# A change to a kernel

A Trainium2 kernel in Tile for eight cores. Each change is traced through the code before it is run; then its result is given, and at the end why.

## The inputs

From the reference program:

~~~python
D_MODEL = 1024
BATCH = 1
SEQ = 1024
DEPTH = 1
CHUNK = 64
D_MIX = D_MODEL
SB_HEADS = 8
SB_HEAD_DIM = 64
D_SB = SB_HEADS * SB_HEAD_DIM
CONV_GROUPS = 8
D_CONV = D_MIX - D_SB
CONV_WIDTH = 3
Q_BLOCK = 128
D_IN_PROJ = 3 * D_SB + 3 * D_CONV
PEER_HEADS = 8
N_KEYS = 128
N_EXPERTS = N_KEYS * N_KEYS
D_KEY = 256
D_HALF = D_KEY // 2
TOPK_HALF = 16
TOPK = 16
TOKEN_BLOCK = 128
EPS = 1e-6
kernel_name = "hymba_stickbreak_shortconv_peer_block"
_drawn_inputs = setup_float32
def setup_float32(seed: int = 0) -> dict:
    key = jax.random.key(0)
    ks = jax.random.split(key, 16)
    f32 = jnp.float32
    def gain(k, n):
        return (1.0 + 0.02 * jax.random.normal(k, (DEPTH, n))).astype(f32)
    return {
        "x": jax.random.normal(ks[0], (BATCH, SEQ, D_MODEL), f32),
        "norm1_g": gain(ks[1], D_MODEL),
        "w_in": jax.random.normal(ks[2], (DEPTH, D_MODEL, D_IN_PROJ), f32) * D_MODEL ** -0.5,
        "q_norm_g": gain(ks[3], SB_HEAD_DIM),
        "k_norm_g": gain(ks[4], SB_HEAD_DIM),
        "conv_w": jax.random.normal(ks[5], (DEPTH, CONV_WIDTH, D_CONV), f32) * CONV_WIDTH ** -0.5,
        "sb_out_g": gain(ks[6], D_SB),
        "conv_out_g": gain(ks[7], D_CONV),
        "w_out": jax.random.normal(ks[8], (DEPTH, D_MIX, D_MODEL), f32) * D_MIX ** -0.5,
        "norm2_g": gain(ks[9], D_MODEL),
        "peer_w_q": jax.random.normal(ks[10], (DEPTH, D_MODEL, PEER_HEADS * D_KEY), f32) * D_MODEL ** -0.5,
        "peer_sub_keys": jax.random.normal(ks[11], (DEPTH, 2, N_KEYS, D_HALF), f32) * D_HALF ** -0.5,
        "peer_u": jax.random.normal(ks[12], (DEPTH, N_EXPERTS, D_MODEL), f32) * D_MODEL ** -0.5,
        "peer_v": jax.random.normal(ks[13], (DEPTH, N_EXPERTS, D_MODEL), f32) * 0.5,
    }
def setup_float32(seed=0):
    import zlib
    import numpy as np
    out = dict(_drawn_inputs(seed))
    spreads = {}
    factors = {'q_norm_g': 11.161,
     'k_norm_g': 15.521,
     'conv_out_g': 2.81,
     'sb_out_g': 5.178,
     'norm2_g': 3.55}
    for name, (base, spread) in spreads.items():
        noise = np.random.default_rng([zlib.crc32(name.encode()), seed]).standard_normal(out[name].shape)
        drawn = base * np.exp(spread * noise) if base else spread * noise
        out[name] = __import__('jax').numpy.asarray(drawn.astype(out[name].dtype))
    for name, factor in factors.items():
        out[name] = (out[name] * factor).astype(out[name].dtype)
    return out
def setup_inputs():
    return {k: jnp.asarray(v).astype(jnp.bfloat16) for k, v in setup_float32(0).items()}
~~~

## The kernel

This version passes the check below.

~~~python
from concourse import mybir, bass
AF = mybir.ActivationFunctionType
OP = mybir.AluOpType
AX = mybir.AxisListType
BF = mybir.dt.bfloat16
F16 = mybir.dt.float16
F32 = mybir.dt.float32
I32 = mybir.dt.int32
GROUPS = [list(range(8))]
EPS = 1e-6
KB = 1024
NH = 2
TH = 512
TO = 64
BIG = 1.0e30
def input_shard_spec():
    cores = ("core_a", "core_b", "hbm")
    return {"peer_u": (None, cores, None), "peer_v": (None, cores, None)}
def kernel(tc, ins, outs):
    nc = tc.nc
    pid = nc.sync.partition_id()
    pida = nc.scalar.partition_id()
    x = ins["x"][0]
    out = outs[0][0]
    E = mybir.EngineType
    big_cm = tc.sbuf_pool(name="big", bufs=1)
    nrm_cm = tc.sbuf_pool(name="nrm", bufs=1)
    ps_cm = tc.psum_pool(name="ps", bufs=8)
    with big_cm as big, nrm_cm as nrm, ps_cm as psp:
        def bt(shape, dt, off, name):
            return big.tile(shape, dt, name=name, offset=off)
        turn = {}
        def rt(shape, dt, offs, name):
            turn[name] = turn.get(name, -1) + 1
            return bt(shape, dt, offs[turn[name] % len(offs)], name)
        def ps(shape=(128, 512), dt=F32, name="b", tag="b"):
            return psp.tile(list(shape), dt, name=name, tag=tag, bufs=3 if tag == "u" else 5)
        def bcast(dst, src, **kw):
            with tc.collective(replica_groups=GROUPS, shared_outs=[dst], sems=1) as cc:
                (r,) = cc.sems
                inc = cc.remote_dma_broadcast_einops(dst, src, remote_sem=r, **kw)
                cc.wait_inc(r, inc, acquire=[dst])
        ones = nrm.tile([128, 128], BF, name="ones")
        nc.vector.memset(ones[:], 1.0)
        idb = nrm.tile([128, 128], BF, name="idb")
        nc.gpsimd.affine_select(out=idb[:], in_=ones[:], pattern=[[1, 128]], base=0,
                                channel_multiplier=-1, compare_op=OP.is_equal, fill=0.0)
        g1t = nrm.tile([8, 128], BF, name="g1t")
        xT = bt([128, 8, 1024], BF, 112 * KB, "xT")
        wraw = bt([128, 6, 8, 64], BF, 144 * KB, "wraw")
        wi = ins["w_in"][0].rearrange("(a p) (g c) -> p a g c", p=128, g=6)
        def load_x(n, d):
            nc.sync.dma_start_transpose(out=xT[:, d:d + 2, n * 512:(n + 1) * 512], in_=x[n * 512:(n + 1) * 512, d * 128:(d + 2) * 128])
        def load_w(i, eng, reg):
            eng.dma_start(out=wraw[:, i], in_=wi[:, :, i, bass.ds(reg * 64, 64)])
        for i in range(2):
            load_w(i, nc.scalar, pida)
        for i in range(4):
            load_x(0, 2 * i)
        for i in range(2, 6):
            load_w(i, nc.sync, pid)
        nc.gpsimd.dma_start(out=g1t[:], in_=ins["norm1_g"][0].rearrange("(a p) -> a p", p=128))
        pidp = nc.gpsimd.partition_id()
        gt = nrm.tile([31, 128], BF, name="gt")
        nc.vector.memset(gt[:], 0.0)
        nc.gpsimd.dma_start(out=gt[16:17, 0:64], in_=ins["q_norm_g"][:, :])
        nc.gpsimd.dma_start(out=gt[17:18, 0:64], in_=ins["k_norm_g"][:, :])
        nc.gpsimd.dma_start(out=gt[28:31, 0:64], in_=ins["conv_w"][0][:, bass.ds(pidp * 64, 64)])
        nc.gpsimd.dma_start(out=gt[0:8, :], in_=ins["norm2_g"][0].rearrange("(a p) -> a p", p=128))
        nc.gpsimd.dma_start(out=gt[8:16, 0:64], in_=ins["sb_out_g"][0].rearrange("(a p) -> a p", p=64))
        nc.gpsimd.dma_start(out=gt[8:16, 64:128], in_=ins["conv_out_g"][0].rearrange("(a p) -> a p", p=64))
        for d in range(0, 8, 2):
            load_x(1, d)
        UT = [bt([128, 8, 1024], BF, 16 * KB * e, f"UT{e}") for e in range(2)]
        def load_u(e, half, d):
            r = half * 512
            nc.sync.dma_start_transpose(out=UT[e][:, d:d + 4, r:r + 512],
                                        in_=ins["peer_u"][0][e * 1024 + r:e * 1024 + r + 512, d * 128:(d + 4) * 128])
        wout = bt([128, 8, 1024], BF, 32 * KB, "wout")
        kT = nrm.tile([128, 2, 128], BF, name="keysT")
        xoT = [bt([128, 8, TO], BF, (144 + h) * KB, f"xoT{h}") for h in range(NH)]
        def load_own(h):
            if h == 0:
                nc.sync.dma_start(out=xoT[0][:], in_=xT[:, :, bass.ds(pid * TO, TO)])
            else:
                nc.sync.dma_start(out=xoT[1][:, :, 0:48], in_=xT[:, :, bass.ds(pid * 48 + TH, 48)])
                nc.sync.dma_start(out=xoT[1][:, :, 48:64], in_=xT[:, :, bass.ds(pid * 16 + TH + 384, 16)])
        load_own(0)
        def load_wout(d):
            for half in range(2):
                nc.sync.dma_start(out=wout[half * 64:half * 64 + 64, :, d * 128:(d + 2) * 128],
                                  in_=ins["w_out"][0][half * 512:(half + 1) * 512, d * 128:(d + 2) * 128].rearrange("(r p) d -> p r d", p=64))
        for d in range(0, 8, 2):
            load_wout(d)
        load_own(1)
        wq = nrm.tile([128, 8, 256], BF, name="wq")
        nc.sync.dma_start(out=wq[:], in_=ins["peer_w_q"][0].rearrange("(a p) c -> p a c", p=128)[:, :, bass.ds(pid * 256, 256)])
        blk = nrm.tile([128, 128], BF, name="blk")
        nc.vector.memset(blk[:], 0.0)
        nc.vector.memset(blk[0:64, 0:64], 1.0)
        nc.vector.memset(blk[64:128, 64:128], 1.0)
        tri = nrm.tile([128, 128], BF, name="tri")
        nc.gpsimd.affine_select(out=tri[:], in_=ones[:], pattern=[[-1, 128]], base=0,
                                channel_multiplier=1, compare_op=OP.is_gt, fill=0.0)
        hid = nrm.tile([128, 128], BF, name="hid")
        nc.gpsimd.tensor_tensor(hid[:], tri[:], idb[:], op=OP.add)
        nc.gpsimd.tensor_scalar(hid[:], hid[:], -BIG, None, op0=OP.mult)
        idf = nrm.tile([128, 128], F32, name="idf")
        nc.gpsimd.tensor_copy(idf[:], idb[:])
        iot = nrm.tile([128, 128], I32, name="iot")
        nc.gpsimd.iota(iot[:], pattern=[[1, 128]], base=0, channel_multiplier=0)
        iotc = nrm.tile([128, 50], I32, name="iotc")
        segs = []
        off = 0
        for a in range(8):
            nb = 16 // (a + 1)
            segs.append((a, off, nb))
            nc.gpsimd.iota(iotc[:, off:off + nb], pattern=[[1, nb]], base=a * 16, channel_multiplier=0)
            off += nb
        nc.gpsimd.iota(iotc[:, off:off + 8], pattern=[[16, 8]], base=8 * 16, channel_multiplier=0)
        tail_off = off
        iotm = nrm.tile([128, 128, 16], BF, name="iotm")
        nc.gpsimd.tensor_copy(iotm[:], iot[:].unsqueeze(2).to_broadcast([128, 128, 16]))
        win = nrm.tile([64, 240], BF, name="win")
        sel = nrm.tile([64, 128], BF, name="sel")
        def make_sel():
            nc.gpsimd.memset(win[:], 1.0)
            for b in (0, 32):
                w = win[b:b + 32]
                nc.gpsimd.affine_select(out=w, in_=w, pattern=[[1, 240]], base=-96,
                                        channel_multiplier=-1, compare_op=OP.is_equal, fill=0.0)
                nc.gpsimd.affine_select(out=w, in_=w, pattern=[[0, 240]], base=-15,
                                        channel_multiplier=1, compare_op=OP.is_gt, fill=0.0)
            nc.sync.dma_start(out=sel[:], in_=win[:, bass.ds(112 - pid * 16, 128)])
        epsc = nrm.tile([128, 1], F32, name="epsc")
        nc.vector.memset(epsc[:], EPS)
        pre = nrm.tile([128, 1], F32, name="pre")
        nc.scalar.activation(pre[:], epsc[:], AF.Sqrt)
        warm = ps(name="warm", tag="u")
        N2 = [slice(0, 512), slice(512, 1024)]
        pj = [[None, None] for _ in range(3)]
        pcs = ps([128, 2, 4, 4], F32, name="pc")
        pc = [pcs[:, 0], pcs[:, 1]]
        wg = [bt([128, 8, 128], F16, (153 + 2 * g) * KB, f"wg{g}") for g in range(3)]
        sq = [bt([128, 1024], BF, (80 + 2 * d) * KB, f"sq{d}") for d in range(8)]
        g1c = nrm.tile([128, 8], F32, name="g1c")
        gc = nrm.tile([128, 31], F32, name="gc")
        gqk = nrm.tile([128, 1], F32, name="gqk")
        def project_one(n, d, g):
            if pj[g][n] is None:
                pj[g][n] = ps(name=f"pj{g}{n}", tag="b" if n == 0 else "u")
            nc.tensor.matmul(pj[g][n][:], wg[g][:, d, :], xT[:, d, N2[n]], start=(d == 0), stop=(d == 7))
        def project(n, d):
            for g in range(3):
                project_one(n, d, g)
        def column_squares(n):
            ds = (1, 3, 5, 6, 7) if n == 0 else range(8)
            for j in range(4):
                for d in ds:
                    c = n * 512 + j * 128
                    nc.tensor.matmul(pc[n][:, j, 0:1], sq[d][:, c:c + 128], ones[:, 0:1], start=(d == ds[0]), stop=(d == 7))
        def square_x(n, d, eng=None):
            (eng or nc.vector).tensor_tensor(sq[d][:, N2[n]], xT[:, d, N2[n]], xT[:, d, N2[n]], op=OP.mult)
        def scale_w(i):
            nc.vector.tensor_tensor(wg[i // 2][:, :, (i % 2) * 64:(i % 2) * 64 + 64], wraw[:, i],
                                    g1c[:].unsqueeze(2).to_broadcast([128, 8, 64]), op=OP.mult)
        def keep_warm(k, warm=warm):
            warm = warm or ps(name="warm", tag="u")
            for _ in range(k):
                nc.tensor.matmul(warm[:], ones[:], ones[:, 0:1].to_broadcast([128, 512]), start=True, stop=True)
        def load_phase():
            keep_warm(10)
            g1p = ps([128, 8], BF, "g1p", "b")
            nc.tensor.transpose(g1p[:], g1t[:], idb[0:8, 0:8])
            keep_warm(8)
            square_x(0, 0)
            square_x(0, 1)
            square_x(0, 2)
            nc.vector.tensor_copy(g1c[:], g1p[:])
            scale_w(0)
            square_x(0, 3)
            scale_w(1)
            for b in range(2):
                nc.vector.tensor_tensor(sq[2 * b + 1][:, 0:512], sq[2 * b + 1][:, 0:512], sq[2 * b][:, 0:512], op=OP.add)
            for d in (4, 5):
                square_x(0, d)
            nc.vector.tensor_tensor(sq[5][:, 0:512], sq[5][:, 0:512], sq[4][:, 0:512], op=OP.add)
            for d in range(8):
                project_one(0, d, 0)
            for d in (6, 7):
                nc.scalar.activation(sq[d][:, N2[0]], xT[:, d, N2[0]], AF.Square)
        def gains():
            gp = ps([128, 31], BF, "gp")
            nc.tensor.transpose(gp[:], gt[:], idb[0:31, 0:31])
            nc.vector.tensor_copy(gc[:], gp[:])
            nc.vector.scalar_tensor_tensor(gqk[0:64], gc[0:64, 16:17], 8.0, gc[0:64, 17:18], op0=OP.mult, op1=OP.mult)
        taps = nrm.tile([128, 3, 64], F16, name="taps")
        def make_taps():
            for w in range(3):
                nc.gpsimd.tensor_scalar(taps[0:64, w], idb[0:64, 0:64], gc[0:64, 28 + w:29 + w], None, op0=OP.mult)
        def rsqrt(dst, xin, tmp):
            nc.vector.tensor_scalar(dst.bitcast(I32), xin.bitcast(I32), -0.5, float(0x5f3759df), op0=OP.mult, op1=OP.add)
            for _ in range(2):
                nc.vector.scalar_tensor_tensor(tmp, dst, -0.5, xin, op0=OP.mult, op1=OP.mult)
                nc.vector.tensor_tensor(tmp, tmp, dst, op=OP.mult)
                nc.vector.scalar_tensor_tensor(dst, tmp, 1.5, dst, op0=OP.add, op1=OP.mult)
        H = slice(64, 128)
        L = slice(0, 64)
        f = []
        for n in range(2):
            o4 = 48 * KB + 8 * KB * n
            f.append(dict(
                sqk=bt([128, 512], BF, (182 + n) * KB, f"sqk{n}"),
                rr=nrm.tile([128, 3, 4], F32, name=f"rr{n}"),
                rk=nrm.tile([128, 4], F32, name=f"rk{n}"),
                wide=bt([128, 4, 2, 64], F32, o4, f"wide{n}"),
                c0=bt([64, 512], F32, o4, f"c0{n}"),
                qf=bt([64, 512], F32, o4 + 2 * KB, f"qf{n}"),
                iv=bt([64, 512], F32, o4 + 4 * KB, f"iv{n}"),
                iv2=bt([64, 512], F32, o4 + 6 * KB, f"ivq{n}"),
                q=bt([64, 512], F16, (176 + n) * KB, f"qT{n}"),
                k=bt([64, 512], F16, (178 + n) * KB, f"kN{n}"),
                vx=bt([128, 512], BF, (180 + n) * KB, f"vx{n}"),
                bc=bt([128, 512], BF, (150 + n) * KB, f"bc{n}"),
                v=bt([128, 4, 64], BF, 72 * KB + 512 * n, f"vs{n}"),
                u0=bt([128, 512], F32, 160 * KB + 8 * KB * n, f"u0{n}"),
                u=bt([128, 514], F16, 162 * KB + 8 * KB * n, f"uu{n}"),
                mixed=bt([128, TH], BF, (73 + n) * KB, f"mixed{n}")))
        mixed = [f[n]["mixed"] for n in range(2)]
        def squares(n):
            t = f[n]
            nc.scalar.activation(t["sqk"][:], pj[0][n][:], AF.Square)
        def pc_squares(n):
            t = f[n]
            for j in range(4):
                nc.tensor.matmul(pc[n][:, j, 1:3], t["sqk"][:, j * 128:(j + 1) * 128], blk[:, 0:128:64], start=True, stop=True)
        def evac_k(n):
            nc.scalar.copy(f[n]["k"][:], pj[0][n][H])
        def evac_x(n):
            if n == 0:
                nc.vector.tensor_copy(f[n]["vx"][:], pj[1][n][:])
            else:
                nc.scalar.copy(f[n]["vx"][:], pj[1][n][:])
        def evac_b(n):
            nc.scalar.copy(f[n]["bc"][:], pj[2][n][:])
        def conv_iv(n):
            nc.gpsimd.tensor_tensor(f[n]["iv2"][:], f[n]["iv"][:], f[n]["iv"][:], op=OP.mult)
        def conv_u(n):
            if n == 0:
                nc.vector.tensor_tensor(f[n]["u0"][L], f[n]["vx"][H], pj[2][n][H], op=OP.mult)
            else:
                nc.gpsimd.tensor_tensor(f[n]["u0"][L], f[n]["vx"][H], f[n]["bc"][H], op=OP.mult)
        def evac_q(n):
            nc.scalar.activation(f[n]["qf"][:], pj[0][n][L], AF.Identity, scale=gqk[L])
        def norms(n, inside=lambda: None):
            t = f[n]
            rr = t["rr"]
            nc.vector.tensor_scalar(rr[:, 0], pc[n][:, :, 0], 1.0 / 1024, EPS, op0=OP.mult, op1=OP.add)
            for i in (1, 2):
                nc.vector.scalar_tensor_tensor(rr[:, i], rr[:, 0], 64 * EPS, pc[n][:, :, i], op0=OP.mult, op1=OP.add)
            inside()
            nc.scalar.activation(rr[:], rr[:], AF.Sqrt)
            nc.vector.reciprocal(rr[:], rr[:])
            if n == 0:
                nc.scalar.activation(pre[:], epsc[:], AF.Softplus)
        def spread(n):
            t = f[n]
            rr = t["rr"]
            if n == 1:
                terms = nrm.tile([128, 2, 2, 4], BF, name="terms")
                nc.vector.tensor_copy(terms[:, 0], rr[:, 0:2])
                nc.vector.tensor_tensor(terms[:, 1], rr[:, 0:2], terms[:, 0], op=OP.subtract)
                t["terms"] = [bt([128, 4, 2, 64], BF, (56 + b) * KB, f"term{b}") for b in range(2)]
                for b in range(2):
                    nc.vector.tensor_copy(t["terms"][b][:], terms[:, b].rearrange("p i j -> p j i").unsqueeze(3).to_broadcast([128, 4, 2, 64]))
            else:
                nc.vector.tensor_copy(t["wide"][:], rr[:, 0:2].rearrange("p i j -> p j i").unsqueeze(3).to_broadcast([128, 4, 2, 64]))
            nc.vector.tensor_scalar(t["rk"][:], rr[:, 2], -1.0, None, op0=OP.mult)
        def row_spread(n, js=range(4)):
            t = f[n]
            wide = t["wide"]
            if 0 in js:
                t["row"] = ps(name="row", tag="u" if n == 0 else "b")
            row = t["row"]
            for j in js:
                if n == 1:
                    for b in range(2):
                        nc.tensor.matmul(row[:, j * 128:(j + 1) * 128], t["terms"][b][:, j].rearrange("p i c -> p (i c)"), idb[:],
                                         start=(b == 0), stop=(b == 1))
                    continue
                nc.tensor.matmul(row[:, j * 128:(j + 1) * 128], wide[:, j].rearrange("p i c -> p (i c)"), idf[:], start=True, stop=True)
        def scaled_q(n):
            t = f[n]
            nc.vector.tensor_tensor(t["q"][:], t["qf"][:], t["row"][H], op=OP.mult)
        def scaled_iv(n):
            t = f[n]
            if n == 0:
                nc.scalar.copy(t["iv"][:], t["row"][L])
            else:
                nc.vector.tensor_copy(t["iv"][:], t["row"][L])
        def transpose_v(n):
            t = f[n]
            vp = ps([128, 4, 64], BF, "vp", "b" if n == 0 else "u")
            for j in range(4):
                nc.tensor.transpose(vp[:, j, :], t["vx"][L, j * 128:(j + 1) * 128], idb[0:64, 0:64])
            return vp
        def evac_v(n):
            t = f[n]
            vp = transpose_v(n)
            nc.vector.tensor_tensor(t["v"][:], vp[:], t["rr"][:, 0].unsqueeze(2).to_broadcast([128, 4, 64]), op=OP.mult)
        def conv_a(n):
            t = f[n]
            u = t["u"]
            if n == 0:
                nc.vector.memset(u[L, 0:2], 0.0)
            else:
                nc.gpsimd.tensor_copy(u[L, 0:2], f[0]["u"][L, 512:514])
            e = nc.vector if n == 0 else nc.gpsimd
            e.tensor_tensor(u[L, 2:514], t["u0"][L], t["iv2"][:], op=OP.mult)
        def conv_mm(n):
            t = f[n]
            cv = ps(name="cv")
            for w in range(3):
                nc.tensor.matmul(cv[L, :], taps[L, w], t["u"][L, w:512 + w], start=(w == 0), stop=(w == 2))
            t["cv"] = cv
        def conv_c(n):
            t = f[n]
            if n == 0:
                nc.vector.tensor_tensor(t["c0"][:], pj[2][n][L], t["iv"][:], op=OP.mult)
            else:
                nc.gpsimd.tensor_tensor(t["c0"][:], t["bc"][L], t["iv"][:], op=OP.mult)
        def conv_out(n):
            t = f[n]
            nc.vector.tensor_tensor(t["mixed"][H, :], t["cv"][L, :], t["c0"][:], op=OP.mult)
        l2 = [bt([128, 512], F32, (96 + 2 * j) * KB, f"l2{j}") for j in range(8)]
        at = [dict(S=None, z={}, cols={}, a={}, o=None) for _ in range(2)]
        def att_z(q, j):
            A = at[q]
            c0 = max(0, 128 * j - 512 * q)
            N = 512 - c0
            A["cols"][j] = (c0, N)
            diag = j >= 4 * q
            z = ps(name="z", tag="u" if q == 0 and j in (1, 2) or q == 1 and j == 0 else "b")
            nc.tensor.matmul(z[:, :N], f[j // 4]["k"][:, (j % 4) * 128:(j % 4) * 128 + 128], f[q]["q"][:, c0:512],
                             start=True, stop=not diag)
            if diag:
                nc.tensor.matmul(z[:, 0:128], idb[:], hid[:], start=False, stop=True)
            A["z"][j] = z
        def att_sp(q, j):
            A = at[q]
            c0, N = A["cols"][j]
            z = A["z"][j]
            sp = rt([128, 512], F16, [128 * KB, 129 * KB, 75 * KB, 76 * KB, 48 * KB, 49 * KB, 50 * KB, 51 * KB], "sp")
            nc.scalar.activation(sp[:, c0:512], z[:, :N], AF.Softplus, scale=f[j // 4]["rr"][:, 2, j % 4:j % 4 + 1])
            nc.scalar.activation(l2[j][:, :N], z[:, :N], AF.Softplus, scale=f[j // 4]["rk"][:, j % 4:j % 4 + 1])
            A["sp", j] = sp
        def att_sum(q, j):
            A = at[q]
            c0, N = A["cols"][j]
            sp, S = A["sp", j], A["S"]
            A["above", j] = (S, A.get("c0p"))
            if j > 0:
                S2 = rt([128, 512], BF, [130 * KB, 131 * KB, 132 * KB, 133 * KB], "S")
                if S is None:
                    nc.vector.tensor_copy(S2[:, c0:512], sp[:, c0:512])
                else:
                    c0p = A["c0p"]
                    if c0p > c0:
                        nc.vector.tensor_copy(S2[:, c0:c0p], sp[:, c0:c0p])
                    nc.vector.tensor_tensor(S2[:, c0p:512], sp[:, c0p:512], S[:, c0p:512], op=OP.add)
                A["S"] = S2
                A["c0p"] = c0
        def att_C(q, j):
            A = at[q]
            c0, N = A["cols"][j]
            S, c0p = A["above", j]
            C = ps(name="C")
            nc.tensor.matmul(C[:, :N], tri[:], A["sp", j][:, c0:512], start=True, stop=(S is None))
            if S is not None:
                nc.tensor.matmul(C[:, c0p - c0:N], ones[:], S[:, c0p:512], start=False, stop=True)
            A["C", j] = C
        def att_add(q, j):
            A = at[q]
            c0, N = A["cols"][j]
            nc.vector.tensor_tensor(l2[j][:, :N], l2[j][:, :N], A["C", j][:, :N], op=OP.add)
        def att_step(q, j):
            att_sp(q, j)
            att_sum(q, j)
            att_C(q, j)
            att_add(q, j)
        def att_exp(q, j):
            A = at[q]
            c0, N = A["cols"][j]
            a = rt([128, 512], BF, [134 * KB, 135 * KB, 77 * KB, 78 * KB], "a")
            nc.scalar.activation(a[:, c0:512], l2[j][:, :N], AF.Exp, scale=-1.0)
            A["a"][j] = a
        def att_o(q, j):
            A = at[q]
            c0, N = A["cols"][j]
            if A["o"] is None:
                A["o"] = ps(name="o")
            nc.tensor.matmul(A["o"][0:64, c0:512], f[j // 4]["v"][:, j % 4, :], A["a"][j][:, c0:512], start=(j == 0), stop=(j == 4 * q + 3))
        def attend(q):
            nc.vector.tensor_copy(mixed[q][0:64, :], at[q]["o"][0:64, :])
        gob = nrm.tile([128, 8, TO], BF, name="gob")
        h2T = [bt([128, 8, 8, TO], BF, (64 + 8 * h) * KB, f"h2T{h}") for h in range(NH)]
        x1n = [bt([128, 4, 128], F32, (176 + 2 * h) * KB, f"x1n{h}") for h in range(NH)]
        x1p = [bt([128, 4, 16, 8], F32, (184 + 2 * h) * KB, f"x1p{h}") for h in range(NH)]
        po = [{} for _ in range(NH)]
        def post_send(h):
            mr = bt([128, 8, TO], BF, 137 * KB, "mr")
            if h == 0:
                bcast(mr[:], mixed[h][:].rearrange("p (s t) -> p s t", s=8), rearrange="R p S t -> S p R t")
            else:
                with tc.collective(replica_groups=GROUPS, shared_outs=[mr[:]], sems=1) as cc:
                    (r,) = cc.sems
                    inc = 0
                    for a, b, c, d in ((0, 384, 0, 48), (384, 512, 48, 64)):
                        inc += cc.remote_dma_broadcast_einops(mr[:, :, c:d], mixed[h][:, a:b].rearrange("p (s t) -> p s t", s=8),
                                                              remote_sem=r, rearrange="R p S t -> S p R t")
                    cc.wait_inc(r, inc, acquire=[mr[:]])
            po[h]["mr"] = mr
        def post_square(h):
            mr = po[h]["mr"]
            msq = bt([128, 8, TO], BF, 138 * KB, "msq")
            nc.vector.tensor_tensor(msq[:], mr[:], mr[:], op=OP.mult)
            mg = bt([128, 8, TO], F16, 139 * KB, "mg")
            nc.vector.tensor_tensor(mg[:], mr[:], gob[:], op=OP.mult)
            po[h].update(msq=msq, mg=mg)
        def post_sum(h):
            mp = ps(name="mp", tag="u" if h == 0 else "b")
            for r in range(8):
                nc.tensor.matmul(mp[:, :TO], blk[:], po[h]["msq"][:, r, :], start=(r == 0), stop=(r == 7))
            po[h]["mp"] = mp
        def root(h, name, acc, n, off):
            r = nrm.tile([128, TO], F32, name=name)
            if h == 0:
                nc.scalar.activation(r[:], acc, AF.Sqrt, scale=1.0 / n, bias=epsc[:])
                nc.vector.reciprocal(r[:], r[:])
            else:
                a = bt([128, TO], F32, 127 * KB + off, name + "a")
                b = bt([128, TO], F32, 127 * KB + 256 + off, name + "b")
                nc.vector.tensor_scalar(a[:], acc, 1.0 / n, EPS, op0=OP.mult, op1=OP.add)
                rsqrt(r[:], a[:], b[:])
            return r
        def post_norm(h):
            mp, mg = po[h]["mp"], po[h]["mg"]
            im = root(h, "im", mp[:, :TO], 512, 0)
            mn = bt([128, 8, TO], F16, 136 * KB, "mn")
            nc.vector.tensor_tensor(mn[:], mg[:], im[:].unsqueeze(1).to_broadcast([128, 8, TO]), op=OP.mult)
            po[h]["mn"] = mn
        def post_out(h):
            mn = po[h]["mn"]
            po[h]["xp"] = []
            for dd, (lo, hi) in enumerate(((0, 6), (6, 8))):
                xp = ps([128, hi - lo, TO], F32, name="xp", tag="b")
                for d in range(hi - lo):
                    for r in range(8):
                        c = (lo + d) * 128
                        nc.tensor.matmul(xp[:, d, :], wout[:, r, c:c + 128], mn[:, r, :], start=(r == 0), stop=(r == 7))
                po[h]["xp"].append(xp)
        def post_add(h, mid=lambda: None):
            x1 = bt([128, 8, TO], F32, 140 * KB, "x1")
            xs = bt([128, 8, TO], BF, 142 * KB, "xs")
            x1s[h] = x1
            for i, dd in enumerate((slice(0, 6), slice(6, 8))):
                nc.vector.tensor_tensor(x1[:, dd], po[h]["xp"][i][:], xoT[h][:, dd], op=OP.add)
                nc.vector.tensor_tensor(xs[:, dd], x1[:, dd], x1[:, dd], op=OP.mult)
            mid()
            np_ = ps(name="np", tag="u" if h == 0 else "b")
            for d in range(8):
                nc.tensor.matmul(np_[:, :TO], ones[:], xs[:, d, :], start=(d == 0), stop=(d == 7))
            xg = bt([128, 8, TO], F32, (80 if h == 0 else 112) * KB, "xg")
            (nc.gpsimd if h == 0 else nc.vector).tensor_tensor(xg[:], x1[:], gc[:, 0:8].unsqueeze(2).to_broadcast([128, 8, TO]), op=OP.mult)
            nc.gpsimd.tensor_copy(x1p[h][:], x1[:].rearrange("p c (m i) -> p m i c", m=4))
            iv2 = root(h, "iv2", np_[:, :TO], 1024, 512)
            if h == 0:
                nc.scalar.activation(pre[:], epsc[:], AF.Softplus)
            ho = bt([128, 8, TO], BF, 143 * KB, "ho")
            nc.vector.tensor_tensor(ho[:], xg[:], iv2[:].unsqueeze(1).to_broadcast([128, 8, TO]), op=OP.mult)
            bcast(h2T[h][:], ho[:], repeat="R p a t -> S p R a t")
            if h == 1:
                hl = bt([128, 8, 64], BF, 138 * KB, "hl")
                nc.vector.tensor_copy(hl[:, :, 0:32], x1s[h][:, :, 32:64])
                nc.vector.tensor_tensor(hl[:, :, 32:64], x1s[h][:, :, 32:64], hl[:, :, 0:32], op=OP.subtract)
                po[h]["hl"] = hl
        def x1_natural(h):
            xt = ps([128, 4, 128], F32, name="xt")
            for m in range(4):
                nc.tensor.transpose(xt[:, m, :], x1p[h][:, m].rearrange("p i c -> p (i c)"), idf[:])
            nc.scalar.copy(x1n[h][:], xt[:])
        def x1_last():
            hl = po[1]["hl"]
            for b in range(2):
                xl = ps([64, 4, 128], F32, name="xl")
                for c in range(4):
                    nc.tensor.matmul(xl[:, c, :], hl[:, b * 4 + c, :], idb[:], start=True, stop=True)
                nc.scalar.copy(x1hl[:, b * 512:b * 512 + 512], xl[:].rearrange("p c d -> p (c d)"))
        x1hl = bt([64, 1024], BF, 184 * KB, "x1hl")
        x1s = {}
        prs = [None] * NH
        qps = {}
        def router_q(h, m):
            qp = ps(name="qp", tag="u" if h == 0 and m == 0 else "b")
            for d in range(8):
                nc.tensor.matmul(qp[:], wq[:, d, m * 128:(m + 1) * 128], h2T[h][:, :, d, :], start=(d == 0), stop=(d == 7))
            qps[h, m] = qp
        rt_ = [{} for _ in range(NH)]
        def router_tiles(h):
            rt_[h].update(qT=bt([128, 2, 512], F16, 124 * KB, "qT"),
                          enc=bt([128, 4, 2, 128], I32, 146 * KB, "enc"),
                          tmp=bt([128, 2, 128], F32, 157 * KB, "tmp"),
                          vv=nrm.tile([128, 4, 2, 16], F32, name="vv"))
        def router_qT(h, m):
            nc.scalar.copy(rt_[h]["qT"][:, m, :], qps[h, m][:])
        def router_t(h, t):
            qT, enc, tmp, vv = (rt_[h][k] for k in ("qT", "enc", "tmp", "vv"))
            spx = ps([128, 2, 128], F32, "spx")
            for j in range(2):
                nc.tensor.matmul(spx[:, j, :], qT[:, j, t * 128:(t + 1) * 128], kT[:, j, :], start=True, stop=True)
            nc.vector.scalar_tensor_tensor(enc[:, t], spx[:].bitcast(I32), -128,
                                           iot[:].unsqueeze(1).to_broadcast([128, 2, 128]),
                                           op0=OP.bitwise_and, op1=OP.bitwise_or)
            for j in range(2):
                ev = enc[:, t, j, :].bitcast(F32)
                nc.vector.max(vv[:, t, j, 0:8], ev)
                nc.vector.match_replace(tmp[:, j, :], vv[:, t, j, 0:8], ev, -3.0e38)
                nc.vector.max(vv[:, t, j, 8:16], tmp[:, j, :])
        def router(h):
            router_tiles(h)
            for m in range(2):
                router_qT(h, m)
            for t in range(4):
                router_t(h, t)
        def router_pick(h):
            vv, tmp = rt_[h]["vv"], rt_[h]["tmp"]
            cand = bt([128, 4, 50], F32, 150 * KB, "cand")
            ra = bt([128, 4, 16, 16], BF, 158 * KB, "ra")
            rb = bt([128, 4, 16, 16], F32, 153 * KB, "rb")
            ii = nrm.tile([128, 4, 2, 16], I32, name="ii")
            nc.vector.tensor_scalar(ii[:], vv[:].bitcast(I32), 127, None, op0=OP.bitwise_and)
            ib = nrm.tile([128, 4, 2, 16], BF, name="ib")
            nc.vector.tensor_copy(ib[:], ii[:])
            for a, o, nb in segs:
                nc.vector.tensor_tensor(cand[:, :, o:o + nb], vv[:, :, 0, a:a + 1].to_broadcast([128, 4, nb]),
                                        vv[:, :, 1, 0:nb], op=OP.add)
            nc.vector.tensor_tensor(cand[:, :, tail_off:tail_off + 8], vv[:, :, 0, 8:16],
                                    vv[:, :, 1, 0:1].to_broadcast([128, 4, 8]), op=OP.add)
            ci = cand[:].bitcast(I32)
            nc.vector.scalar_tensor_tensor(ci, ci, -256, iotc[:].unsqueeze(1).to_broadcast([128, 4, 50]),
                                           op0=OP.bitwise_and, op1=OP.bitwise_or)
            top = nrm.tile([128, 4, 16], F32, name="top")
            for t in range(4):
                nc.vector.max(top[:, t, 0:8], cand[:, t, :])
                nc.vector.match_replace(tmp[:, 0, 0:50], top[:, t, 0:8], cand[:, t, :], -3.0e38)
                nc.vector.max(top[:, t, 8:16], tmp[:, 0, 0:50])
            pk = nrm.tile([128, 3, 4, 16], F32, name="pk")
            pos = nrm.tile([128, 4, 16], I32, name="pos")
            posb = nrm.tile([128, 4, 16], BF, name="posb")
            for j in range(2):
                if j == 0:
                    nc.vector.tensor_scalar(pos[:], top[:].bitcast(I32), 240, 4, op0=OP.bitwise_and, op1=OP.logical_shift_right)
                else:
                    nc.vector.tensor_scalar(pos[:], top[:].bitcast(I32), 15, None, op0=OP.bitwise_and)
                nc.vector.tensor_copy(posb[:], pos[:])
                for t in range(4):
                    nc.vector.tensor_tensor(ra[:, t], posb[:, t].unsqueeze(1).to_broadcast([128, 16, 16]),
                                            iotm[:, 0:16, :], op=OP.is_equal)
                    nc.vector.tensor_tensor(rb[:, t], ra[:, t], ib[:, t, j, :].unsqueeze(2).to_broadcast([128, 16, 16]), op=OP.mult)
                    nc.vector.tensor_reduce(out=pk[:, j, t, :], in_=rb[:, t].rearrange("p a k -> p k a"), axis=AX.X, op=OP.add)
            ex = nrm.tile([128, 4, 16], F32, name="ex")
            sm = nrm.tile([128, 4], F32, name="sm")
            nc.vector.tensor_tensor(ex[:], top[:], top[:, :, 0:1].to_broadcast([128, 4, 16]), op=OP.subtract)
            nc.scalar.activation(ex[:], ex[:], AF.Exp)
            nc.vector.tensor_reduce(out=sm[:], in_=ex[:], axis=AX.X, op=OP.add)
            nc.vector.reciprocal(sm[:], sm[:])
            nc.vector.tensor_tensor(pk[:, 2], ex[:], sm[:].unsqueeze(2).to_broadcast([128, 4, 16]), op=OP.mult)
            pkb = nrm.tile([128, 3, 4, 16], BF, name="pkb")
            nc.vector.tensor_copy(pkb[:], pk[:])
            pr = bt([16, 8, 3, TO], BF, 146 * KB, "prsend")
            for j in range(3):
                pp = ps([16, 512], BF, "pp")
                for t in range(4):
                    nc.tensor.transpose(pp[:, t * 128:(t + 1) * 128], pkb[:, j, t, :], idb[:])
                nc.scalar.copy(pr[:, :, j, :], pp[:].rearrange("k (s t) -> k s t", s=8))
            pb = nrm.tile([128, 3, TO], BF, name="pb", bufs=2)
            bcast(pb[:], pr[:], rearrange="R k S j t -> S (R k) j t")
            return pb
        Gr = [bt([128, 8, 16, TO], BF, (128 + 16 * h) * KB, f"Gr{h}") for h in range(NH)]
        def gates(h, pb):
            Gs = bt([128, 8, 16, TO], BF, 112 * KB, "Gs")
            gv = Gs[:].rearrange("p c i t -> p t (c i)")
            for c in range(TO // 16):
                ts = slice(c * 16, c * 16 + 16)
                A = bt([128, 128, 16], BF, (160 + 8 * (c % 2)) * KB, "ohA")
                B = bt([128, 128, 16], BF, (164 + 8 * (c % 2)) * KB, "ohB")
                nc.vector.tensor_tensor(A[:], iotm[:], pb[:, 0, ts].unsqueeze(1).to_broadcast([128, 128, 16]), op=OP.is_equal)
                nc.vector.tensor_tensor(B[:], iotm[:], pb[:, 1, ts].unsqueeze(1).to_broadcast([128, 128, 16]), op=OP.is_equal)
                nc.vector.tensor_tensor(B[:], B[:], pb[:, 2, ts].unsqueeze(1).to_broadcast([128, 128, 16]), op=OP.mult)
                for t4 in range(4):
                    g = ps([128, 4, 128], F32, "g")
                    for i in range(4):
                        t = t4 * 4 + i
                        nc.tensor.matmul(g[:, i, :], B[:, :, t], A[:, :, t], start=True, stop=True)
                    nc.scalar.copy(gv[:, c * 16 + t4 * 4:c * 16 + t4 * 4 + 4, :], g[:])
            bcast(Gr[h][:], Gs[:], rearrange="R p S i t -> S p R i t")
        W = [[bt([128, TH], BF, (80 + 16 * h + i) * KB, f"W{h}_{i}") for i in range(16)] for h in range(NH)]
        us = {}
        def up_mm(h, i):
            u = ps(name="u", tag="u")
            for d in range(8):
                nc.tensor.matmul(u[:], UT[i // 8][:, d, (i % 8) * 128:(i % 8 + 1) * 128],
                                 h2T[h][:, :, d, :].rearrange("p r (m t) -> p m r t", t=16), start=(d == 0), stop=(d == 7))
            us[h, i] = u
        def gelu(h, i):
            nc.scalar.activation(W[h][i][:], us[h, i][:], AF.Gelu)
        def up(h, first=0):
            for i in range(first, 16):
                up_mm(h, i)
                gelu(h, i)
        def weigh(h):
            for i in range(16):
                wv = W[h][i][:].rearrange("p (m r t) -> p m r t", m=4, r=8)
                nc.vector.tensor_tensor(wv, wv, Gr[h][:, :, i, :].rearrange("p r (m t) -> p m r t", t=16), op=OP.mult)
        def part_tile(h, m):
            return bt([128, 1024], BF, (64 + 2 * m) * KB, f"part{h}{m}")
        def down_half(h, m, V, part, n):
            yp = ps(name=f"yp{n}", tag="b" if h and n else "u")
            last = (h, m) == (1, 3)
            if last:
                nc.tensor.matmul(yp[:], sel[:], x1hl[:, N2[n]], start=True, stop=False)
            for i in range(16):
                nc.tensor.matmul(yp[:], W[h][i][:, m * 128:(m + 1) * 128], V[i // 4][:, i % 4, N2[n]],
                                 start=(i == 0 and not last), stop=(i == 15))
            if n == 0 or last:
                nc.scalar.copy(part[:, N2[n]], yp[:])
            else:
                nc.vector.tensor_copy(part[:, N2[n]], yp[:])
        def down(h, m, V, part):
            for n in range(2):
                down_half(h, m, V, part, n)
        def store(h, m, fall):
            k = 4 - h
            rows = out[h * TH:h * TH + 128 * k, :]
            nc.sync.dma_start(out=rows.rearrange("(r k i) (c d) -> k (i c) r d", i=16, k=k, c=8)[m], in_=fall)
        with tc.manual_schedule(engines={E.Activation, E.DVE, E.PE, E.Pool, E.SP}):
            load_phase()
            scale_w(2)
            for d in range(3):
                square_x(1, d, nc.gpsimd)
            squares(0)
            gains()
            make_taps()
            column_squares(0)
            pc_squares(0)
            evac_q(0)
            norms(0)
            spread(0)
            scale_w(3)
            keep_warm(5, None)
            row_spread(0)
            evac_k(0)
            for d in range(3):
                project_one(0, d, 1)
            scale_w(4)
            scaled_q(0)
            scaled_iv(0)
            conv_iv(0)
            for d in range(3, 6):
                square_x(1, d, nc.gpsimd)
            nc.gpsimd.tensor_copy(gob[:], gc[:, 8:16].unsqueeze(2).to_broadcast([128, 8, TO]))
            scale_w(5)
            for j in (3, 2, 1, 0):
                att_z(0, j)
            for d in (6, 7):
                square_x(1, d)
            def p0(g, *ds):
                for d in ds:
                    project_one(0, d, g)
            att_sp(0, 3)
            att_sum(0, 3)
            att_C(0, 3)
            p0(1, 3, 4, 5)
            att_sp(0, 2)
            att_sum(0, 2)
            att_add(0, 3)
            att_C(0, 2)
            p0(1, 6, 7)
            att_sp(0, 1)
            att_sum(0, 1)
            att_add(0, 2)
            p0(2, 0)
            att_C(0, 1)
            p0(2, 1, 2, 3)
            evac_x(0)
            att_sp(0, 0)
            att_add(0, 1)
            p0(2, 4, 5, 6, 7)
            vp = transpose_v(0)
            conv_u(0)
            att_sum(0, 0)
            att_C(0, 0)
            att_add(0, 0)
            conv_a(0)
            for d in range(2):
                project_one(1, d, 0)
            for d in range(2, 6):
                project_one(1, d, 0)
            conv_mm(0)
            conv_c(0)
            conv_out(0)
            for j in (3, 2):
                att_exp(0, j)
            for j in range(4):
                nc.scalar.activation(f[0]["v"][:, j, :], vp[:, j, :], AF.Copy, scale=f[0]["rr"][:, 0, j:j + 1])
            for j in (1, 0):
                att_exp(0, j)
            for j in (0, 1, 2, 3):
                att_o(0, j)
            for d in (6, 7):
                project_one(1, d, 0)
            column_squares(1)
            attend(0)
            nc.scalar.activation(pre[:], epsc[:], AF.Sqrt)
            squares(1)
            evac_q(1)
            evac_k(1)
            post_send(0)
            nc.sync.dma_start_transpose(out=kT[:].rearrange("p j k -> p (j k)"), in_=ins["peer_sub_keys"][0].rearrange("j k d -> (j k) d"))
            load_u(0, 0, 0)
            load_u(0, 0, 4)
            for d in range(2):
                project_one(1, d, 1)
            pc_squares(1)
            for d in (2, 3):
                project_one(1, d, 1)
            post_square(0)
            post_sum(0)
            for d in range(4, 8):
                project_one(1, d, 1)
            for d in (0, 1, 2):
                project_one(1, d, 2)
            norms(1, lambda: post_norm(0))
            spread(1)
            evac_x(1)
            post_out(0)
            row_spread(1)
            post_add(0, lambda: scaled_q(1))
            scaled_iv(1)
            for d in (3, 4, 5):
                project_one(1, d, 2)
            att_z(1, 7)
            att_z(1, 6)
            att_z(1, 5)
            for e, half in ((0, 1), (1, 0), (1, 1)):
                for d in (0, 4):
                    load_u(e, half, d)
            att_z(1, 4)
            def att_mid(j):
                att_sp(1, j)
                att_sum(1, j)
                att_C(1, j)
                att_add(1, j)
            att_mid(7)
            att_z(1, 3)
            evac_v(1)
            project_one(1, 6, 2)
            att_mid(6)
            att_z(1, 2)
            project_one(1, 7, 2)
            att_z(1, 0)
            att_sp(1, 5)
            att_sum(1, 5)
            att_C(1, 5)
            att_sp(1, 4)
            att_sum(1, 4)
            evac_b(1)
            att_C(1, 4)
            router_q(0, 0)
            att_add(1, 5)
            att_z(1, 1)
            att_sp(1, 3)
            att_sum(1, 3)
            conv_u(1)
            conv_iv(1)
            conv_a(1)
            conv_c(1)
            make_sel()
            att_add(1, 4)
            att_C(1, 3)
            att_add(1, 3)
            router_q(0, 1)
            att_mid(2)
            att_sp(1, 1)
            att_sum(1, 1)
            router_tiles(0)
            router_qT(0, 0)
            att_C(1, 1)
            att_add(1, 1)
            att_sp(1, 0)
            router_qT(0, 1)
            att_sum(1, 0)
            up_mm(0, 0)
            att_C(1, 0)
            att_add(1, 0)
            conv_mm(1)
            conv_out(1)
            up_mm(0, 1)
            for j in range(4):
                att_exp(1, j)
            for j in range(4):
                att_o(1, j)
                att_exp(1, j + 4)
            up_mm(0, 2)
            for j in range(4, 8):
                att_o(1, j)
            attend(1)
            post_send(1)
            for i in range(3):
                gelu(0, i)
            def up_one(*ii):
                for i in ii:
                    up_mm(0, i)
                    gelu(0, i)
            x1_natural(0)
            router_t(0, 0)
            post_square(1)
            router_t(0, 1)
            up_one(3, 4)
            post_sum(1)
            up_one(5, 6)
            post_norm(1)
            post_out(1)
            router_t(0, 2)
            up_one(7)
            post_add(1, lambda: up_one(8, 9))
            router_t(0, 3)
            up_one(10)
            x1_natural(1)
            up_one(*range(11, 16))
            x1_last()
            router_q(1, 0)
            router_q(1, 1)
        V = [bt([128, 4, 1024], BF, (32 + 8 * q) * KB, f"V{q}") for q in range(4)]
        vsrc = ins["peer_v"][0].rearrange("(g p) d -> p g d", p=128)
        with tc.manual_schedule(engines={E.SP}):
            for q in range(16):
                nc.sync.dma_start(out=V[q // 4][:, q % 4], in_=vsrc[:, q])
        pb0 = router_pick(0)
        router(1)
        gates(0, pb0)
        weigh(0)
        gates(1, router_pick(1))
        up(1)
        weigh(1)
        part0 = bt([128, 4, 1024], BF, 64 * KB, "part0")
        rcv0 = bt([128, 4, 8, 128], BF, 72 * KB, "rcv0")
        for m in range(4):
            down(0, m, V, part0[:, m])
        with tc.collective(replica_groups=GROUPS, shared_outs=[rcv0[:]], sems=1) as cc:
            (r,) = cc.sems
            inc = 0
            for m in range(4):
                inc += cc.remote_dma_broadcast_einops(rcv0[:, m], part0[:, m].rearrange("p (c d) -> p c d", c=8), remote_sem=r,
                                                      rearrange="R (S i) c d -> S (i c) R d")
            cc.wait_inc(r, inc, acquire=[rcv0[:]])
        sum0 = bt([128, 4, 128], F32, 16 * KB, "sum0")
        fin0 = bt([128, 4, 128], BF, 26 * KB, "fin0")
        fall0 = bt([128, 8, 4, 128], BF, 0, "fall0")
        parts = [bt([128, 1024], BF, (18 + 2 * m) * KB, f"part1{m}") for m in range(4)]
        rcvs = [bt([128, 8, 128], BF, (112 + 2 * m) * KB, f"rcv1{m}") for m in range(4)]
        sums = [bt([128, 128], F32, 120 * KB + 1024 * m, f"sum1{m}") for m in range(4)]
        fins = [bt([128, 128], BF, 124 * KB + 1024 * m, f"fin1{m}") for m in range(4)]
        fall1 = [bt([128, 8, 128], BF, (144 + 2 * m) * KB, f"fall1{m}") for m in range(4)]
        def total0():
            nc.vector.tensor_reduce(out=sum0[:], in_=rcv0[:].rearrange("p m r d -> p m d r"), axis=AX.X, op=OP.add)
            nc.vector.tensor_tensor(fin0[:], sum0[:], x1n[0][:], op=OP.add)
            bcast(fall0[:], fin0[:], repeat="R p m d -> S p R m d")
            for k in range(4):
                store(0, k, fall0[:, :, k, :])
        def finish(m):
            nc.vector.tensor_reduce(out=sums[m][:], in_=rcvs[m][:].rearrange("p r d -> p d r"), axis=AX.X, op=OP.add)
            nc.vector.tensor_tensor(fins[m][:], sums[m][:], x1n[1][:, m, :], op=OP.add)
            bcast(fall1[m][:], fins[m][:], repeat="R p d -> S p R d")
            store(1, m, fall1[m][:])
        rcvl = [bt([128, 8, 64], BF, (152 + n) * KB, f"rcvl{n}") for n in range(2)]
        finl = [nrm.tile([128, 64], BF, name=f"finl{n}") for n in range(2)]
        falll = [bt([128, 8, 64], BF, (154 + n) * KB, f"falll{n}") for n in range(2)]
        dst = out[2 * TH - 128:2 * TH, :].rearrange("p (n d) -> n p d", n=2)
        def send_last(n):
            bcast(rcvl[n][:], parts[3][:, N2[n]].rearrange("p (c d) -> p c d", c=8), rearrange="R p S d -> S p R d")
        def finish_last(n):
            with nc.allow_low_precision("summed in fp32, stored as the output's bf16"):
                nc.vector.tensor_reduce(out=finl[n][:], in_=rcvl[n][:].rearrange("p r d -> p d r"), axis=AX.X, op=OP.add)
            bcast(falll[n][:], finl[n][:], repeat="R p d -> S p R d")
            nc.sync.dma_start(out=dst[n], in_=falll[n][:].rearrange("p s d -> p (s d)"))
        with tc.manual_schedule(engines={E.PE, E.DVE, E.Activation, E.Pool, E.SP}):
            for m in range(4):
                down_half(1, m, V, parts[m], 0)
                if m:
                    finish(m - 1)
                else:
                    total0()
                if m == 3:
                    send_last(0)
                down_half(1, m, V, parts[m], 1)
                if m == 3:
                    finish_last(0)
                    send_last(1)
                else:
                    bcast(rcvs[m][:], parts[m][:].rearrange("p (c d) -> p c d", c=8), rearrange="R (S i) c d -> S (i c) R d")
            finish_last(1)
~~~

## The check

Each version is built for the chip and then run in the instruction-level simulator with its race detector on. The run must end, and the outputs must be finite and agree with the reference within bounds. A version can fail by a data race, a semaphore race, a deadlock, NaN or inf, wrong values, a read of memory that it has not written, or a refusal by the build. The simulator fills memory that was never written with NaN and refuses most reads of bytes that still belong to an earlier tile. Tile gives a tile its slot at its first write; tiles of one tag take their slots in the order in which the code first writes them, while other ready work may be reordered; a deadlock over slots is found when the kernel is built.

## Change 1, to the kernel above

~~~diff
--- before.py
+++ after.py
@@ -319,6 +319,13 @@
             e.tensor_tensor(u[L, 2:514], t["u0"][L], t["iv2"][:], op=OP.mult)
         def conv_mm(n):
             t = f[n]
+            if n == 1:
+                nc.gpsimd.tensor_scalar(t["u0"][L], t["u"][L, 0:512], gc[L, 28:29], None, op0=OP.mult)
+                for w in (1, 2):
+                    nc.gpsimd.scalar_tensor_tensor(t["u0"][L], t["u"][L, w:512 + w], gc[L, 28 + w:29 + w], t["u0"][L],
+                                                   op0=OP.mult, op1=OP.add)
+                t["cv"] = t["u0"]
+                return
             cv = ps(name="cv")
             for w in range(3):
                 nc.tensor.matmul(cv[L, :], taps[L, w], t["u"][L, w:512 + w], start=(w == 0), stop=(w == 2))
@@ -331,7 +338,7 @@
                 nc.gpsimd.tensor_tensor(t["c0"][:], t["bc"][L], t["iv"][:], op=OP.mult)
         def conv_out(n):
             t = f[n]
-            nc.vector.tensor_tensor(t["mixed"][H, :], t["cv"][L, :], t["c0"][:], op=OP.mult)
+            (nc.vector if n == 0 else nc.gpsimd).tensor_tensor(t["mixed"][H, :], t["cv"][L, :], t["c0"][:], op=OP.mult)
         l2 = [bt([128, 512], F32, (96 + 2 * j) * KB, f"l2{j}") for j in range(8)]
         at = [dict(S=None, z={}, cols={}, a={}, o=None) for _ in range(2)]
         def att_z(q, j):
@@ -785,6 +792,8 @@
             conv_iv(1)
             conv_a(1)
             conv_c(1)
+            conv_mm(1)
+            conv_out(1)
             make_sel()
             att_add(1, 4)
             att_C(1, 3)
@@ -803,8 +812,6 @@
             up_mm(0, 0)
             att_C(1, 0)
             att_add(1, 0)
-            conv_mm(1)
-            conv_out(1)
             up_mm(0, 1)
             for j in range(4):
                 att_exp(1, j)
~~~

### Trace

1. The hunks in order.
   - `conv_mm`: for n == 1, three Pool ops write `t["u0"][L]` (F32, [64, 512], 168 KB) from `t["u"]` (F16, 170 KB) and `gc[L, 28:31]`, and `t["cv"] = t["u0"]`. One PSUM tile of tag "b" named "cv" goes.
   - `conv_out`: for n == 1 the engine becomes Pool, writing `mixed[1][64:128]` (BF, 74 KB).
   - Schedule: `conv_mm(1)` and `conv_out(1)` move to just after `conv_c(1)`, before `make_sel()`.
   - The old place, after `att_add(1, 0)`, is removed.

2. Is every operand legal on Pool? The Trainium skill's PSUM page says GpSimd cannot touch PSUM. `u0`, `u`, `gc`, `c0` and `mixed` all come from `bt` or `nrm.tile`, so they are SBUF. `t["cv"]` is now `u0`, not a `ps` tile. Pointer scalars `gc[L, 28:29]` are F32 [64, 1]. `make_taps` already runs `nc.gpsimd.tensor_scalar` with `gc[0:64, 28 + w:29 + w]`. `scalar_tensor_tensor` on Pool is new; the printed code has it on vector only. The skill does not list it as barred from GpSimd, and no printed line refuses it.

3. Do the taps mean the same? `taps[0:64, w] = idb * gc[:, 28 + w]`, a diagonal, so the matmul gives cv[c, t] = sum over w of g[c, w] * u[c, t + w]. The new ops give u[0:512]*g0, then u[1:513]*g1 + u0, then u[2:514]*g2 + u0. The slice `w:512 + w` has 512 columns for w = 0, 1, 2, ending at 514, the width of `u`. The values match, with F32 taps in place of F16.

4. Are the gains on the right partitions? `gt[28:31, 0:64]` holds conv_w as three rows; the transpose gives `gc[c, 28 + w]`, c in 0..63. `gc` is written whole in `gains()`, well before.

5. Does overwriting `u0` lose a live value? `conv_u(1)` writes `u0[L]`; `conv_a(1)` reads it into `u[L, 2:514]`; nothing later reads the old `u0`. At n = 1, `u0` takes 168..170 KB and `u` takes 170 KB to 171 KB + 4 bytes: no overlap. The in-place accumulation has out and in1 at identical addresses, element for element.

6. Does Pool order hold? `conv_u`, `conv_iv`, `conv_a`, `conv_c`, the three ops and the multiply are all Pool. The skill warns that consecutive Pool instructions are no barrier between Q7 cores where a reader takes partitions another core wrote. The tap ops stay on partitions 0..63 throughout. `conv_out` reads 0..63 and writes 64..127, whose next reader is the send; Tile tracks these tile accesses and emits its waits. `conv_u(1)` already crosses from H to L in that way.

7. Are all inputs written before the moved place? `u[L, 0:2]` comes from `f[0]["u"][L, 512:514]` in `conv_a(1)`. `c0` is from `conv_c(1)`, directly above. `iv` was written by `scaled_iv(1)`, and `bc` by `evac_b(1)`. No input was produced between the new place and the old.

8. Is `mixed[1]` at 74 KB free that early? It covers 74..75 KB, [128, 512] BF. The "sp" slots at 75 and 76 KB and the "a" slots at 77 and 78 KB lie above; `vs1` ends at 73 KB. `h2T[1]` covers 72..80 KB and includes it, but is written only by `post_add(1)`, after `post_send(1)`. `sq` begins at 80 KB. `h2T[0]` covers 64..72 KB. `attend(1)` later writes partitions 0..63 of the same tile, disjoint from H. A first write on Pool instead of DVE changes only which engine claims the slot.

9. Is 168..170 KB held past a new tenant? `ohA` of odd c starts at 168 KB in `gates`, far later. `wg` spans 153..159 KB and `u0` of n = 0 sits at 160 KB. No tile lands on the range between the places.

10. Do the tags deadlock? One "b" tile, `cv`, is dropped between `C(1,0)` and `o` of q = 1. With five buffers each later "b" tile needs one release fewer, so waits only shift to earlier tiles. The next "b" user is now `o`: z(1,1), C(1,3), qp(0,1), C(1,2), C(1,1), C(1,0) precede, and C(1,3) is released by `att_add(1, 3)`. That precedes it in DVE order. Next is `xt`; qp(0,1) is read by `router_qT(0, 1)`, also earlier. `spx` follows; C(1,2) is released in `att_mid(2)`. All close.

11. Does Pool's longer list block anything? `make_sel` follows it and feeds only `sel`, used in the last down. `post_send(1)` waits for `mixed`, and none of the added Pool ops waits on anything later than `evac_b(1)`. No cycle forms. Nothing added uses a semaphore by hand.

12. The riskiest access is the in-place `scalar_tensor_tensor` on Pool into `u0`; the identical F32 range and the spent `conv_a(1)` read close it. Its acceptance on Pool is the residual doubt. The forecast is that the version passes.

Verdict before the run: it passes the check (chance of passing: 77 in 100).

### Result

The version was refused by the build.

~~~text
ValueError: I-803: Engine Pool is invalid for TensorScalarPtr instruction. Must be DVE. A scalar_tensor_tensor runs only on the Vector engine (DVE), and the compiler refuses the program. Use nc.vector.scalar_tensor_tensor
~~~

## Trying a fix

The message refuses a `scalar_tensor_tensor` placed on Pool: the build accepts it on DVE alone. Change 1 adds such a call, `nc.gpsimd.scalar_tensor_tensor`, in `conv_mm` for n == 1; it is emitted for w = 1 and w = 2. Steps 2 and 12 left its acceptance open. No other printed `scalar_tensor_tensor` is on `nc.gpsimd`. The first tap's `tensor_scalar` has the form that `make_taps` already runs on Pool, so it stays. The repair has to give each product plus sum through ops that Pool takes. Moving the two calls to `nc.vector` would build, but would put on DVE work that the change gives to Pool. A `tensor_scalar` and a `tensor_tensor` keep it on Pool and need one F32 [64, 512] scratch. `iv2` fits: its last reader, `conv_a(1)`, comes earlier on Pool.

~~~diff
--- before.py
+++ after.py
@@ -323,6 +323,6 @@
                 nc.gpsimd.tensor_scalar(t["u0"][L], t["u"][L, 0:512], gc[L, 28:29], None, op0=OP.mult)
                 for w in (1, 2):
-                    nc.gpsimd.scalar_tensor_tensor(t["u0"][L], t["u"][L, w:512 + w], gc[L, 28 + w:29 + w], t["u0"][L],
-                                                   op0=OP.mult, op1=OP.add)
+                    nc.gpsimd.tensor_scalar(t["iv2"][:], t["u"][L, w:512 + w], gc[L, 28 + w:29 + w], None, op0=OP.mult)
+                    nc.gpsimd.tensor_tensor(t["u0"][L], t["u0"][L], t["iv2"][:], op=OP.add)
                 t["cv"] = t["u0"]
                 return
~~~

Both replacement ops have forms that the passing kernel already runs on Pool, and the sum of three taps is unchanged. The new risk is the reuse of `iv2` at 62 to 64 KB: `c0` ends at 58 KB, the term tiles at 58 KB, and `V3`, the next tenant, is written after the manual block. All operands stay on partitions 0 to 63. A fault hidden behind the refusal, in the earlier write of `mixed[1]`, is the remaining doubt, and a small one. Chance of passing: 90 in 100.

The patched version passed the check.

The run confirms that Pool takes both replacement ops and the kept first tap, and that `iv2` can serve as scratch; the patched version was not run on a chip. The patch cures the fault for the check and keeps the change: all three taps and `conv_out(1)` stay on Pool at the early place. It gives up the fused form: two instructions become four, joined through `iv2`. No other printed place needs mending.

## Why change 1 failed

The rule comes from the build's message: a `scalar_tensor_tensor` runs only on the Vector engine. The operands' memory, their values and the order of events play no part in it. Before the change these lines were protected because the n == 1 taps were matmuls on TensorE into the PSUM tile `cv`, and `conv_mm` held no such instruction.

On a chip. The build refuses this version, so no program exists and nothing reaches a chip.

The trace in hindsight. Step 2 went wrong. It noted "`scalar_tensor_tensor` on Pool is new; the printed code has it on vector only", then closed with "no printed line refuses it", so silence was taken as leave. The legality of the plain `tensor_scalar` with the same pointer scalar was real, and the patched version passes with it, but it says nothing of the two-tensor form. The printed kernel gave a hint, not proof: every `scalar_tensor_tensor` (`rsqrt`, `norms`, `gains`, `router_t`, `router_pick`) is on `nc.vector`, while the compute that Pool gets is `tensor_scalar`, `tensor_tensor`, `tensor_copy`, `iota`, `affine_select` and `memset`. Step 12 named this as the residual doubt and still ranked it below a pass.

Step 10's count holds: the five "b" tiles before `o` are C(1,3), qp(0,1), C(1,2), C(1,1), C(1,0); z(1,1), which the step also lists as preceding, is the sixth back. The run of the patched version, which keeps the early place, showed no second fault.

To carry over. When a change puts a `scalar_tensor_tensor` on Pool, or on any engine but the Vector engine, expect the build to refuse it, since it runs only on the Vector engine; a `tensor_scalar` with the same pointer scalar on Pool is no evidence for it.
